# A change to a kernel

A Trainium2 kernel in raw Bass. Each change is traced through the code before it is run; then its result is given, and at the end why.

## The inputs

From the reference program:

~~~python
D_MODEL = 1024
BATCH = 1
SEQ = 1024
DEPTH = 2
DEC_BATCH = 8
DEC_SEQ = 4
PAST_LEN = 256
PAGE_SIZE = 128
NSA_HEADS = 8
NSA_KV_HEADS = 2
HEAD_DIM = 64
NSA_WIDTH = NSA_HEADS * HEAD_DIM
NSA_HG = NSA_HEADS // NSA_KV_HEADS
CMP_BLOCK = 32
CMP_HIDDEN = 2 * HEAD_DIM
SEL_BLOCK = 64
TOP_N = 16
WINDOW = 512
Q_BLOCK = 128
FORCE_BONUS = 1.0e4
ROPE_THETA = 10000.0
SSD_HEADS = 16
SSD_HEAD_DIM = 64
SSD_INNER = SSD_HEADS * SSD_HEAD_DIM
SSD_GROUPS = 2
SSD_STATE = 128
SSD_CONV = 4
SSD_CONV_CH = SSD_INNER + 2 * SSD_GROUPS * SSD_STATE
SSD_CHUNK = 64
GLA_HEADS = 4
GLA_DK = 128
GLA_DV = 256
GLA_KEY_WIDTH = GLA_HEADS * GLA_DK
GLA_VAL_WIDTH = GLA_HEADS * GLA_DV
GLA_GATE_RANK = 16
GLA_TAU = 16.0
GLA_CHUNK = 32
N_EVEN = (DEPTH + 1) // 2
N_ODD = DEPTH // 2
EVEN_SPLIT = [NSA_WIDTH, 3 * NSA_HEADS, 6 * NSA_KV_HEADS * HEAD_DIM, NSA_WIDTH,
              SSD_INNER, SSD_CONV_CH, SSD_HEADS]
EVEN_IN = sum(EVEN_SPLIT)
MIX_EVEN = NSA_WIDTH + SSD_INNER
F32 = jnp.float32
~~~

The reference program's inputs, by name, type and shape:

~~~text
x_prompt: float32 [1, 1024, 1024]
x_sample: float32 [8, 4, 1024]
c_prompt: float32 [1, 1024]
c_sample: float32 [8, 1024]
cache_nsa: float32 [1, 20, 128, 4, 2, 64]
cache_nsa_win: float32 [1, 8, 256, 2, 2, 64]
state_ssd_conv: float32 [1, 8, 3, 1536]
state_ssd: float32 [1, 8, 16, 64, 128]
state_gla: float32 [1, 8, 4, 128, 256]
page_table: int32 [8, 2]
norm_w: float32 [2, 1024]
w_mod: float32 [2, 1024, 3072]
b_mod: float32 [2, 3072]
w_in_even: float32 [1, 1024, 4392]
w_out_even: float32 [1, 1536, 1024]
nsa_cmp_pe: float32 [1, 2, 32, 64]
nsa_cmp_w1: float32 [1, 2, 2048, 128]
nsa_cmp_w2: float32 [1, 2, 128, 64]
ssd_conv_w: float32 [1, 4, 1536]
ssd_conv_b: float32 [1, 1536]
ssd_dt_bias: float32 [1, 16]
ssd_a_log: float32 [1, 16]
ssd_d: float32 [1, 16]
ssd_norm_w: float32 [1, 1024]
w_in_odd: float32 [1, 1024, 3088]
gla_w_gate2: float32 [1, 16, 512]
gla_b_gate: float32 [1, 512]
gla_norm_w: float32 [1, 256]
w_out_odd: float32 [1, 1024, 1024]
final_norm_w: float32 [1024]
~~~

## The kernel

This version passes the check below. Parts that the changes do not touch are left out, as marked.

~~~python
from contextlib import ExitStack
import numpy as np
import concourse.bass as bass
from concourse import mybir
F32 = mybir.dt.float32
F32R = mybir.dt.float32r
BF16 = mybir.dt.bfloat16
I32 = mybir.dt.int32
ALU = mybir.AluOpType
ACT = mybir.ActivationFunctionType
AX = mybir.AxisListType
P = 128
D = 1024
KD = D // P
TP = 1024
DB, DS = 8, 4
TS = DB * DS
# ... lines 18 to 24 left out
H, G, HD = 8, 2, 64
HG = H // G
CB = 32
NCP = TP // CB
NCS = PAST // CB
# ... lines 30 to 58 left out
B_WIDTH = 864
def shape_constants():
# ... lines 61 to 92 left out
    half = HD // 2
# ... lines 94 to 114 left out
def bank(e, b, n=512):
    return e.ps[:, b, 0:n]
def mm(nc, out, lhsT, rhs, start, stop):
    return nc.tensor.matmul(out, lhsT, rhs, start=start, stop=stop, skip_group_check=True)
def make_link(eng, sem, count):
    def link(ins):
        count[0] += 1
        ins.then_inc(sem, 1)
        eng.wait_ge(sem, count[0])
# ... lines 124 to 132 left out
def load_mod_half(eng, e, l, kind, half, buf, sem):
    s = kind * D + half * 512
    eng.dma_start(buf, e.w_mod[l, :, s:s + 512].rearrange("(k p) n -> p k n", p=P)).then_inc(sem, 16)
def mod_products(nc, e, buf, b):
    for k in range(KD):
        for j in range(4):
            last = mm(nc, e.ps[32 * j:32 * (j + 1), b, 0:P], e.cT[:, 9 * k:9 * k + 32], buf[:, k, j * P:(j + 1) * P], k == 0, k == KD - 1)
    return last
def mod_turn(nc, e, mrow, b, at):
    for half in range(2):
        last = nc.tensor.transpose(e.ps[:, b, at + half * P:at + (half + 1) * P], mrow[:, half, :], e.ident)
    return last
def mod_finish(nc, e, link, l, kind, b, at):
    s = VEC["b_mod"][0] + 24 * l + 8 * kind
    out = e.mod[:, l, 8 * kind:8 * kind + 8, :]
    link(nc.vector.tensor_tensor(out, e.ps[:, b, at:at + 256].rearrange("p (f c) -> p f c", c=32)[:, :, 0:9], e.vec[:, s:s + 8][:, :, None].broadcast_to([P, 8, 9]), ALU.add))
    if kind == 1:
        s = VEC["norm_w"][0] + 8 * l
        link(nc.vector.scalar_tensor_tensor(out, out, 1.0, e.vec[:, s:s + 8][:, :, None].broadcast_to([P, 8, 9]), ALU.add, ALU.mult))
def load_attn_w(eng, e, w, sem, cols):
    s, n = cols
    eng.dma_start(w[:, :, 0:n], e.w_in_even[0].rearrange("(k p) n -> p k n", p=P)[:, :, s:s + n]).then_inc(sem, 16)
def block_load(nc, e, hT):
    with ExitStack() as ctx:
# ... lines 157 to 159 left out
        wm = sb("w_mod_rows", [P, 2, KD, D])
# ... lines 161 to 163 left out
        mrow, masks = sb("mod_rows", [P, 2, P]), sb("mask_rows", [P, B_WIDTH])
        consts_in, masks_in, c_in, vec_in = (new_sem(nc, s) for s in ("consts_in", "masks_in", "c_in", "vec_in"))
        x_in = [new_sem(nc, f"x_in{m}") for m in range(NT)]
        wmod_in = [[new_sem(nc, f"w_mod_in{i}{half}") for half in range(2)] for i in range(2)]
        names = ("x_transposed", "h_copied_dve", "h_copied_act", "c_vec_transposed", "c_T_ready", "c_T_zeroed", "mod_done", "mod_rows_ready", "mod_turned", "mod_taken",
                 "x_squared", "x_var", "x_std", "x_scaled", "ss_zeroed")
        xt_done, copied_dve, copied_act, cv_done, c_ready, c_zeroed, mod_done, mod_rows, mod_turned, mod_taken, squared, var_ready, std_ready, scaled, ss_zeroed = \
            (new_sem(nc, s) for s in names)
        BATCHES = ((0, 4), (4, NT))
        with nc.Block() as block:
# ... lines 174 to 190 left out
            def _(pool):
                nc.gpsimd.memset(cT[:, 9 * KD:], 0.0).then_inc(c_zeroed, 1)
                nc.gpsimd.memset(ss[:, :], 1.0).then_inc(ss_zeroed, 1)
                for name, src in (("b_mod", e.b_mod.rearrange("l (f p) -> (l f) p", p=P)),
# ... lines 195 to 201 left out
                    pool.dma_start(vrows[s:t, :], src).then_inc(vec_in, 16)
# ... lines 203 to 207 left out
            def _(pe):
# ... lines 209 to 215 left out
                nc.tensor.transpose(e.ps[:, 5, NVEC:NVEC + NCW], wrows[:, :], e.ident[0:NCW, 0:NCW]).then_inc(cv_done, 1)
                for m in range(NT):
                    r = rows(m)
                    pe.wait_ge(scaled, m + 1)
                    for half in range(2):
                        if m >= 2:
                            pe.wait_ge((copied_dve, copied_act)[half], m - 1)
# ... lines 223 to 228 left out
                for i in range(2):
                    if i:
                        pe.wait_ge(mod_rows, i)
                    for half in range(2):
                        pe.wait_ge(wmod_in[i][half], 16)
# ... lines 234 to 238 left out
                    mod_turn(nc, e, mrow, 4, 0).then_inc(mod_turned, 1)
            @block.scalar
            def _(act):
# ... lines 242 to 249 left out
                def copies(a, b):
                    for m in range(a, b):
                        act.wait_ge(xt_done, 2 * m + 2)
                        nc.scalar.copy(hT[:, 4:8, m * P:m * P + rows(m)], e.ps[:, 2 * (m % 2) + 1, :].rearrange("p (k t) -> p k t", k=4)[:, :, 0:rows(m)]).then_inc(copied_act, 1)
# ... lines 254 to 260 left out
                for i in range(2):
# ... lines 262 to 264 left out
                    nc.scalar.copy(mrow[:, :, :], e.ps[:, 6:8, 0:P]).then_inc(mod_rows, 1)
                act.wait_ge(mod_taken, 2)
                act.wait_ge(copied_dve, NT)
                act.wait_ge(copied_act, NT)
# ... lines 269 to 271 left out
            def _(dve):
                link = make_link(dve, e.dve_step, e.dve_n)
                for x, (a, b) in enumerate(BATCHES):
# ... lines 275 to 281 left out
                    for m in range(a, b):
                        r = rows(m)
                        nc.vector.tensor_scalar(xin[0:r, m, :], xin[0:r, m, :], ss[0:r, m:m + 1], None, ALU.mult).then_inc(scaled, 1)
                for m in range(NT):
                    dve.wait_ge(xt_done, 2 * m + 1)
                    nc.vector.tensor_copy(hT[:, 0:4, m * P:m * P + rows(m)], e.ps[:, 2 * (m % 2), :].rearrange("p (k t) -> p k t", k=4)[:, :, 0:rows(m)]).then_inc(copied_dve, 1)
# ... lines 288 to 294 left out
                dve.wait_ge(copied_dve, NT)
                dve.wait_ge(copied_act, NT)
# ... lines 297 to 311 left out
def load_page(sp, e, A, numbers, i):
    number = sp.value_load(numbers[0:1, i:i + 1], min_val=0, max_val=NPOOL - 1)
    src = e.cache_nsa[0][bass.ds(number, 1), :, :, :, :].rearrange("n t a g d -> (n t) (a g d)")
    sp.dma_start(page_slot(A, i)[:, 0:512], src).then_inc(A.page_in[i % 4], 16)
    sp.dma_start(page_slot(A, i)[:, 512:768], e.cache_nsa_win[0, i // NPG, (i % NPG) * PAGE:(i % NPG + 1) * PAGE].rearrange("t a g d -> t (a g d)")).then_inc(A.page_in[i % 4], 16)
def block_attn_proj(nc, e, hT, A):
    cols = ATTN_COLS
    with ExitStack() as ctx:
# ... lines 320 to 334 left out
        def bank_freed(eng, g):
            c, x = g // NT, g % NT
            if x == 0:
                eng.wait_ge(part_ready, c + 1)
            elif c == 0:
                eng.wait_ge(q_freed, x)
            else:
                eng.wait_ge(kv_freed, (c - 1) * NT + x)
        with nc.Block() as block:
            @block.sync
            def _(sp):
# ... lines 346 to 356 left out
                for hh in range(HG):
                    for g in range(G):
                        sp.dma_start(A.w_za[:, :, hh * P + g * HD:hh * P + (g + 1) * HD], wv[:, :, (g * HG + hh) * HD:(g * HG + hh + 1) * HD]).then_inc(A.w_za_in, 16)
# ... lines 360 to 372 left out
            def _(pe):
# ... lines 374 to 404 left out
                nc.tensor.transpose(e.ps[:, 6, 0:2 * CB], per[:, :, :].rearrange("p a d -> p (a d)"), e.ident[0:2 * CB, 0:2 * CB]).then_inc(pe_ready, 1)
# ... lines 406 to 416 left out
            def _(act):
                def parts(c):
                    act.wait_ge(proj_done, c * NT + 1)
                    nc.scalar.copy(part[:, c % 2, 0:cols[c][1]], e.ps[:, c * NT % 4, 0:cols[c][1]]).then_inc(part_ready, 1)
# ... lines 421 to 429 left out
                for m in range(NT):
                    src, r = projected(1, m), rows(m)
                    nc.scalar.activation(A.gates[0:r, m, :], src[:, 0:24], ACT.Sigmoid)
                    nc.scalar.copy(A.kvrow[0:r, m, 0:384], src[:, 24:408]).then_inc(kv_freed, 1)
# ... lines 434 to 438 left out
                for m in range(NT):
                    src = projected(2, m)
                    nc.scalar.copy(A.kvrow[0:rows(m), m, 384:768], src[:, 0:384]).then_inc(kv_freed, 1)
                for m in range(NT):
# ... lines 443 to 445 left out
                    nc.scalar.copy(A.KT[:, :, at:at + r], e.ps[:, 6 + i % 2, 0:256].rearrange("p (j t) -> p j t", j=2)[:, :, 0:r]).then_inc(tr_act, 1)
            @block.vector
            def _(dve):
# ... lines 449 to 484 left out
                for m in range(NTP):
# ... lines 486 to 488 left out
                    src = e.ps[:, 4 + i % 2, 0:256].rearrange("p (v n c) -> p v n c", v=2, c=CB)
# ... lines 490 to 509 left out
Z_GROUPS = [(hh, c) for c in range(len(CHUNKS)) for hh in range(HG)]
Z_EARLY = 8
def z_product(nc, e, A, x, bank):
    hh, c = Z_GROUPS[x]
    s, n = CHUNKS[c]
    for k in range(KD):
        last = mm(nc, e.ps[:, bank, 0:n], A.w_za[:, k, hh * P:(hh + 1) * P], A.hT[:, k, s:s + n], k == 0, k == KD - 1)
    return last
def z_silu(nc, e, A, x, bank):
    hh, c = Z_GROUPS[x]
    s, n = CHUNKS[c]
    return nc.scalar.activation(A.oT[:, hh, s:s + n], e.ps[:, bank, 0:n], ACT.Silu)
def block_past(nc, e, A):
    NP = DB * NPG
    with ExitStack() as ctx:
# ... lines 525 to 536 left out
        with nc.Block() as block:
# ... lines 538 to 557 left out
            def _(pe):
                for i in range(NP):
# ... lines 560 to 563 left out
                    for j in range(4):
                        s = (0, 128, 256, 512)[j]
                        at = j % 2 * P
                        last = nc.tensor.transpose(e.ps[:, i % 2 + 2 * (j // 2), at:at + P], page_slot(A, i)[:, s:s + P], e.ident)
# ... lines 568 to 592 left out
                for g in range(G):
                    for h in range(HG):
# ... lines 595 to 601 left out
            def _(act):
                for i in range(NP):
                    act.wait_ge(tr_done, i + 1)
                    nc.scalar.copy(A.KT[:, :, TP + i * P:TP + (i + 1) * P], e.ps[:, 2 + i % 2, 0:256].rearrange("p (j t) -> p j t", j=2)).then_inc(tr_act, 1)
# ... lines 606 to 618 left out
            def _(dve):
                for i in range(NP):
                    dve.wait_ge(tr_done, i + 1)
                    out = A.cmpT[:, :, TP + i * P:TP + (i + 1) * P].rearrange("p v (n c) -> p v n c", c=CB)
                    src = e.ps[:, i % 2, 0:256].rearrange("p (v n c) -> p v n c", v=2, c=CB)
                    nc.vector.tensor_tensor(out, src, A.peT[:, :].rearrange("p (v c) -> p v c", v=2)[:, :, None, :].broadcast_to([P, 2, 4, CB]),
# ... lines 625 to 628 left out
                for h in range(HG):
# ... lines 630 to 634 left out
def block_attn_samples(nc, e, A):
    NK = PAST + TS
    with ExitStack() as ctx:
        def sb(name, shape, dt=F32):
            return ctx.enter_context(nc.sbuf_tensor(name, shape, dt))
        QS = sb("q_block_diagonal", [P, DB, G, HG * DS])
        p, pc = sb("p_samples", [P, 2, 2, NK]), sb("p_cmp_samples", [P, 2, NCS])
        pT, pcT = sb("p_T_samples", [P, 2, 2, 384]), sb("p_cmp_T_samples", [NCS, 2, P])
# ... lines 643 to 650 left out
        with nc.Block() as block:
            @block.sync
            def _(sp):
# ... lines 654 to 656 left out
                for i in range(DB * NPG):
                    number = sp.value_load(numbers[0:1, i:i + 1], min_val=0, max_val=NPOOL - 1)
                    src = e.cache_nsa[0][bass.ds(number, 1), :, :, :, :].rearrange("n t a g d -> (n t) (a g d)")
                    sp.dma_start(vpast[:, i, 0:128], src[:, 384:512]).then_inc(vpast_in, 16)
                for f in range(2):
                    for br in range(3):
                        for b in range(4):
                            src = e.g_save.rearrange("(b t) (a h) -> b a h t", t=DS, a=3)[4 * f + b, br].rearrange("h (t x) -> h t x", x=1)
                            sp.dma_start(grow[32 * b:32 * (b + 1), f, br:br + 1], src, allow_slow_non_contiguous=True).then_inc(g_in, 16)
# ... lines 666 to 675 left out
            def _(pe):
# ... lines 677 to 691 left out
                for f in range(2):
                    pe.wait_ge(p_ready, f + 1)
                    pe.wait_ge(z_taken, 2 * (f + 1))
                    for br in range(2):
                        for j, (s, n) in enumerate(((0, P), (P, P), (PAST, TS))):
                            nc.tensor.transpose(e.ps[0:n, 4 * f + 2 + br, j * P:(j + 1) * P], p[:, f, br, s:s + n], e.ident)
                    nc.tensor.transpose(e.ps[0:NCS, 4 * f + 2, 384:512], pc[:, f, :], e.ident).then_inc(pt_done, 1)
                pe.wait_ge(vpast_in, 16 * (DB * NPG + 1))
                for f in range(2):
# ... lines 701 to 703 left out
                    for br in range(2):
                        out = e.ps[:, 4 * f + 1, (br + 1) * P:(br + 2) * P]
                        mm(nc, out, pT[0:TS, f, br, PAST:384], A.kvrow[0:TS, NTP, (384, 640)[br]:(512, 768)[br]], True, False)
                        for b in range(4):
                            for n in range(NPG):
                                last = mm(nc, out[32 * b:32 * (b + 1)], pT[:, f, br, n * P + 32 * b:n * P + 32 * (b + 1)],
# ... lines 710 to 724 left out
            def _(dve):
# ... lines 726 to 737 left out
                for f in range(2):
                    dve.wait_ge(pt_done, f + 1)
                    for br in range(2):
                        nc.vector.tensor_copy(pT[:, f, br, 0:PAST], e.ps[:, 4 * f + 2 + br, 0:PAST])
                        nc.vector.tensor_copy(pT[0:TS, f, br, PAST:384], e.ps[0:TS, 4 * f + 2 + br, PAST:384])
# ... lines 743 to 763 left out
def attention_units():
    units = []
    for i in range(NTP):
        units.append(("cmp", i, 0, 0))
        units += [("att", i, br, hh) for br in range(2) for hh in range(HG)]
    return units
SAMPLES_AT = 8
LATE_MODS = ((0, 2), (1, 0), (1, 1), (1, 2))
def block_attn_prompt(nc, e, A, S):
# ... lines 773 to 780 left out
    for i in range(NTP):
        closes[at["cmp", i, 0, 0]] = (i, 0)
        closes[at["att", i, 0, HG - 1]] = (i, 1)
        closes[at["att", i, 1, HG - 1]] = (i, 2)
    lows, counts, banks, before, small = [], [], [], [], 0
    for n, (kind, i, br, hh) in enumerate(units):
# ... lines 787 to 798 left out
    jobs = {6 + 8 * j: j for j in range(2 * len(LATE_MODS))}
    groups, slot, engine_of, order_of, totals, closing, job_group = {}, 0, [], [], [0, 0], {}, {}
    for n, u in enumerate(units):
        blocks = [(0, g) for g in range(G)] if u[0] == "cmp" else [(b, g) for b in range(counts[n]) for g in range(G)]
        groups[n] = []
        for x in range(0, len(blocks), 4):
            eng = len(engine_of) % 2
            groups[n].append((len(engine_of), slot % 8, blocks[x:x + 4]))
            slot += 1
            engine_of.append(eng)
            totals[eng] += 1
            order_of.append(totals[eng])
        for f in fins[n]:
            closing[f] = len(engine_of)
            engine_of.append(1)
            totals[1] += 1
            order_of.append(totals[1])
        if n == SAMPLES_AT:
            sample_group = len(engine_of)
            engine_of.append(0)
            totals[0] += 1
            order_of.append(totals[0])
        if n in jobs:
            job_group[jobs[n]] = len(engine_of)
            for eng in (1, 0) if jobs[n] in (3, 5) else (1,):
                engine_of.append(eng)
                totals[eng] += 1
                order_of.append(totals[eng])
    with ExitStack() as ctx:
        def sb(name, shape, dt=F32):
            return ctx.enter_context(nc.sbuf_tensor(name, shape, dt))
        p, pT = sb("p_att", [P, 2, G, 1024]), sb("p_T_att", [P, 8, 512])
        scaled, coefT = sb("o_scaled", [P, 2, 3, 512]), sb("coef_T", [P, 2, 512])
        mx, neg = sb("row_max_cmp", [P, 2, H]), sb("neg_max_att", [P, 4, G])
        den, coef = sb("den_att", [P, 2, 3, H]), sb("coef_att", [P, 2, 3, H])
        wm, mrow = sb("w_mod_late", [P, KD, 512]), sb("mod_rows_late", [P, 2, P])
        wm_in, gates_saved = new_sem(nc, "w_mod_late_in"), new_sem(nc, "gates_saved")
        o_smp_in = new_sem(nc, "o_samples_in")
        names = ("scores", "neg_ready", "p_ready", "turned", "copied_dve", "copied_act", "pv_done", "coef_ready", "o_scaled", "o_joined")
# ... lines 838 to 844 stand in the diff
        with nc.Block() as block:
            @block.sync
            def _(sp):
                for g in range(G):
                    dst = A.o_smp[:, :].rearrange("p (h g d) -> p h g d", h=HG, g=G)[:, :, g, :]
                    sp.dma_start(dst, e.o_save[:, g * HG * HD:(g + 1) * HG * HD].rearrange("t (h d) -> t h d", d=HD)).then_inc(o_smp_in, 16)
                for f in range(2):
                    load_w_ssd(sp, e, S, f)
                for j in range(2 * len(LATE_MODS)):
# ... lines 854 to 856 left out
                    load_mod_half(sp, e, l, kind, j % 2, wm[:, :, :], wm_in)
                    if kind == 2:
                        wait_copied(sp, job_group[j])
                        for q in range(4):
                            s = j % 2 * 512 + q * P
                            sp.dma_start(e.gate_save[l, :, s:s + P], mrow[32 * q:32 * q + 9, j % 2, :]).then_inc(gates_saved, 16)
                sp.wait_ge(gates_saved, 16 * 16)
            @block.tensor
            def _(pe):
# ... lines 866 to 877 stand in the diff
                        pe.wait_ge(p_ready, heads_done[before[n]])
                    tok = slice(i * P, (i + 1) * P)
                    if kind == "cmp":
                        mask = e.B["cmp"][:, i * NCP:(i + 1) * NCP][:, None, :].broadcast_to([P, HG, NCP])
                        for g in range(G):
                            mm(nc, e.ps[:, banks[n][g][0], 0:HG * NCP].rearrange("p (h n) -> p h n", h=HG), e.identb, mask, True, False)
                        for h in range(HG):
                            for g in range(G):
                                half = slice(g * HD, (g + 1) * HD)
                                last = mm(nc, e.ps[:, banks[n][g][0], h * NCP:(h + 1) * NCP], A.QT[half, h, tok], A.kccT[half, 0:NCP], False, True)
                    else:
# ... lines 889 to 893 left out
                        for c in range(-(-nb // 4)):
# ... lines 895 to 897 left out
                            for g in range(G):
                                half = slice(g * HD, (g + 1) * HD)
                                last = mm(nc, e.ps[:, banks[n][g][c], 0:nc_ * P], A.QT[half, hh, tok], A.KT[half, br, start:start + nc_ * P], not masked, True)
                    last.then_inc(s_done, 1)
                def turn(n, some):
# ... lines 903 to 930 stand in the diff
                            for h in range(HG):
                                for half in range(G):
                                    last = mm(nc, e.ps[half * HD:(half + 1) * HD, bank, h * P:(h + 1) * P], A.vcd[:, half, h * HD:(h + 1) * HD],
                                              pT[:, s, half * P:(half + 1) * P], True, True)
                            continue
                        for x, (b, half) in enumerate(blocks):
                            v = (384, 640)[br] + half * HD
                            last = mm(nc, e.ps[half * HD:(half + 1) * HD, bank, hh * P:(hh + 1) * P], A.kvrow[:, lows[n] + b, v:v + HD],
                                      pT[:, s, x * P:(x + 1) * P], b == 0, b == counts[n] - 1)
                    last.then_inc(pv_done, 1)
# ... lines 941 to 949 stand in the diff
                    if n + 1 < len(units):
                        scores(n + 1)
                    turn(n, groups[n])
                    if n:
                        values(n - 1)
# ... lines 955 to 960 left out
                    if n in jobs:
                        mod_job(jobs[n])
            @block.scalar
            def _(act):
                def head_exp(n, g):
                    kind, i, br, hh = units[n]
# ... lines 967 to 969 left out
                        nc.scalar.activation(c, c, ACT.Exp).then_inc(p_ready, 1)
                    else:
                        h = g * HG + hh
                        nc.scalar.activation(p[:, n % 2, g, 0:counts[n] * P], head_scores(n, g), ACT.Exp, bias=neg[:, n % 4, g:g + 1],
                                             accum_out=den[:, i % 2, br + 1, h:h + 1]).then_inc(p_ready, 1)
# ... lines 975 to 987 stand in the diff
                    for x in range(max(len(mine), len(heads))):
                        if x < len(mine):
                            copy_group(mine[x])
                        if x < len(heads):
                            head_exp(n + 1, heads[x])
                    for f in fins[n] if n >= 0 else []:
                        copy_coef(*f)
                    if n in jobs:
                        j = jobs[n]
                        g = job_group[j]
# ... lines 998 to 1004 stand in the diff
                for i in range(NTP):
                    o = scaled[:, i % 2, 0, :]
                    pool.wait_ge(o_scaled, 3 * i + 2)
                    link(nc.gpsimd.tensor_tensor(o, o, scaled[:, i % 2, 1, :], ALU.add))
                    pool.wait_ge(o_scaled, 3 * i + 3)
                    link(nc.gpsimd.tensor_tensor(o, o, scaled[:, i % 2, 2, :], ALU.add))
                    z = A.oT[:, :, i * P:(i + 1) * P]
                    nc.gpsimd.tensor_tensor(z, z, o.rearrange("p (h t) -> p h t", h=HG), ALU.mult).then_inc(o_joined, 1)
            @block.vector
            def _(dve):
                link = make_link(dve, e.dve_step, e.dve_n)
                def head_max(n, g):
                    kind, i, br, hh = units[n]
                    dve.wait_ge(s_done, n + 1)
                    if kind == "cmp":
                        b = banks[n][0][0]
                        sc = e.ps[:, b:b + 2, 0:HG * NCP].rearrange("p g (h n) -> p g h n", h=HG)
                        top = mx[:, i % 2, :].rearrange("p (g h) -> p g h", g=G)
                        link(nc.vector.tensor_reduce(top, sc, AX.X, ALU.max))
                        nc.vector.tensor_tensor(p[:, n % 2, 0, 0:H * NCP].rearrange("p (g h n) -> p g h n", g=G, h=HG), sc,
                                                top[:, :, :, None].broadcast_to([P, G, HG, NCP]), ALU.subtract).then_inc(neg_ready, 1)
                    else:
                        nc.vector.tensor_reduce(neg[:, n % 4, g:g + 1], head_scores(n, g), AX.X, ALU.max, negate=True).then_inc(neg_ready, 1)
# ... lines 1028 to 1034 stand in the diff
                    dve.wait_ge(p_ready, heads_done[n])
                    if kind == 0:
                        link(nc.vector.tensor_reduce(c, p[:, n % 2, 0, 0:H * NCP].rearrange("p (h n) -> p h n", h=H), AX.X, ALU.add))
                        link(nc.vector.reciprocal(c, c))
                    else:
# ... lines 1040 to 1043 left out
                        last = nc.vector.tensor_scalar(c, c, e.F["valid"], None, ALU.mult)
                    last.then_inc(coef_ready, 1)
                def scale(i, kind):
                    q = 3 * i + kind
                    dve.wait_ge(pv_done, at["cmp", i, 0, 0] + 1 if kind == 0 else at["att", i, kind - 1, HG - 1] + 1)
# ... lines 1049 to 1055 stand in the diff
                    for x in range(max(len(mine), len(heads))):
                        if x < len(heads):
                            head_max(n + 1, heads[x])
                        if x < len(mine):
                            copy_group(mine[x])
                    if n in closes:
                        close(n)
                    for f in fins[n] if n >= 0 else []:
                        scale(*f)
# ... lines 1065 to 1075 stand in the diff
def load_w_ssd(sp, e, S, f):
    s = SSD_COLS[f]
    sp.dma_start(S.w[:, f % 2, :, :], e.w_in_even[0, :, s:s + P].rearrange("(k p) n -> p k n", p=P)).then_inc(S.w_in[f % 2], 16)
def block_ssd_proj(nc, e, hT, S):
    NF = len(SSD_COLS)
    with ExitStack() as ctx:
# ... lines 1082 to 1096 left out
        with nc.Block() as block:
# ... lines 1098 to 1109 left out
            def _(pe):
# ... lines 1111 to 1125 left out
                def last_rows(b):
# ... lines 1127 to 1130 left out
                    for f in range(4 * b, 4 * b + 4):
                        last = nc.tensor.transpose(e.ps[0:27, 6 + b % 2, (f % 4) * P:(f % 4 + 1) * P], cv[:, f, :], e.ident)
# ... lines 1133 to 1147 left out
                for f in range(KC):
                    last = nc.tensor.transpose(e.ps[:, 6, f * 24:(f + 1) * 24], prow[:, f * P:(f + 1) * P], e.ident[0:24, 0:24])
# ... lines 1150 to 1160 left out
            def _(act):
                def high_h(c):
                    s, n = CHUNKS[c]
                    for k in (0, 4):
                        nc.scalar.copy(hhi[:, k:k + 4, s:s + n], hT[:, k:k + 4, s:s + n]).then_inc(h_high, 1)
                def high_w(f):
# ... lines 1167 to 1169 left out
                    nc.scalar.copy(whi[:, f % 2, :, :], w[:, f % 2, :, :]).then_inc(w_high, 1)
# ... lines 1171 to 1173 left out
                for c, (s, n) in enumerate(CHUNKS):
                    act.wait_ge(part_done, c + 1)
                    nc.scalar.copy(dtp[:, s:s + n], e.ps[:, 3 + c, 0:n]).then_inc(part_ready, 1)
# ... lines 1177 to 1186 left out
                for f in range(NF):
# ... lines 1188 to 1192 left out
                    for c, (s, n) in enumerate(CHUNKS):
# ... lines 1194 to 1197 left out
                        elif c < 2:
                            nc.scalar.copy(raw[:, f % 2, 3 + s:3 + s + n], e.ps[:, g % 6, 0:n]).then_inc(taken, 1)
                        else:
                            nc.scalar.copy(raw[:, f % 2, 3 + s:3 + TP], e.ps[:, g % 6, 0:LAST])
                            nc.scalar.copy(raws[:, f % 2, :, 3:3 + DS], e.ps[:, g % 6, LAST:n].rearrange("p (b t) -> p b t", t=DS)).then_inc(taken, 1)
                        if c == 0 and 1 <= f <= KC:
                            silu(f - 1)
                    if KC < f <= KC + 3:
                        b = f - KC - 1
                        act.wait_ge(cv_turned, b + 1)
                        nc.scalar.copy(cvrow[:, b * 512:(b + 1) * 512], e.ps[0:27, 6 + b % 2, :]).then_inc(cv_copied, 1)
# ... lines 1209 to 1270 left out
def block_ssd_scan(nc, e, S):
# ... lines 1272 to 1277 left out
    with ExitStack() as ctx:
# ... lines 1279 to 1297 left out
        names = ("state_in", "dta_wide", "c_masked", "exps_in", "exps_out", "L_in", "L_out", "W_ready", "x_in", "b_masked", "x_ready", "nat_decayed", "nat_ready",
                 "intra", "inter", "y_gated", "squared", "summed", "var", "std", "scaled", "turned")
# ... lines 1300 to 1321 left out
        before = {}
        for n, ui in enumerate(order):
            before[ui] = [[x for x in order[:n] if b in uses[x]][-1] for b in uses[ui] if any(b in uses[x] for x in order[:n])]
        with nc.Block() as block:
# ... lines 1326 to 1340 left out
            def _(pe):
# ... lines 1342 to 1352 left out
                for u, i in order:
                    b = unit(u, i)
                    tok = slice(i * P, (i + 1) * P)
                    if u == "sp":
                        for x in range(2):
                            for q in range(4):
                                mm(nc, e.ps[row(q), b, x * P:(x + 1) * P], S.convT[:, 2 * q + x, tok_s], e.ident, True, True)
                            for q in range(4):
                                mm(nc, e.ps[row(q), b, 256 + x * P:256 + (x + 1) * P], S.zT[:, 2 * q + x, tok_s], e.ident, True, True)
                        for q in range(4):
                            mm(nc, e.ps[row(q), b + 1, 0:P], S.convT[:, 8 + q // 2, tok_s], e.ident, True, True)
# ... lines 1364 to 1366 left out
                        for x, (w, v) in enumerate(((e.F["trib"][0:R, :], dta), (e.F["oneb"][0:R, :], dta), (e.ident[0:R, 0:R], xd))):
# ... lines 1368 to 1380 left out
                    if u == "st":
                        if i % 2 == 0:
                            pe.wait_ge(s_in, 16 * (i + 2))
                        for j in range(8):
                            last = nc.tensor.transpose(e.ps[:, b + j // 4, (j % 4) * P:(j % 4 + 1) * P], nat[i][:, j, :], e.ident)
# ... lines 1386 to 1464 left out
            def _(act):
                def copies(i):
                    act.wait_ge(done["cb"], i + 1)
                    nc.scalar.copy(bt[:, i % 2, :], e.ps[:, pair[("cb", i)] + 1, 0:256]).then_inc(taken["cb", "act"], 1)
# ... lines 1469 to 1471 left out
                    nc.scalar.copy(xsb[:, i % 3, :].rearrange("p (b n) -> p b n", b=2), both("xs", i)).then_inc(taken["xs", "act"], 1)
# ... lines 1473 to 1477 left out
                def gate_rows(i):
                    act.wait_ge(done["z"], i + 1)
                    nc.scalar.copy(zs[:, i % 2, :].rearrange("p (b n) -> p b n", b=2), both("z", i)).then_inc(taken["z", "act"], 1)
# ... lines 1481 to 1487 left out
                def sample_copies():
                    act.wait_ge(done["sp"], 1)
                    nc.scalar.copy(xz[:, :], e.ps[:, pair["sp", 0], :]).then_inc(x_in, 1)
# ... lines 1491 to 1507 left out
                nc.scalar.copy(zs[:, 0, :].rearrange("p (b n) -> p b n", b=2), both("out", 0)).then_inc(taken["out", "act"], 1)
                for b in range(DB):
# ... lines 1510 to 1515 left out
                    nc.scalar.copy(hbT[b % 2].rearrange("p (b n) -> p b n", b=2), both("st", b)).then_inc(taken["st", "act"], 1)
# ... lines 1517 to 1678 left out
def block_out_rows(nc, e, name, W, mix, K, l, by_head, h2):
    with ExitStack() as ctx:
# ... lines 1681 to 1693 left out
        w_high, w_rest_dve, w_rest_pool, mix_high, mix_rest, done, gate_ready, scaled, x_ready, squared, var_ready, std_ready, normed, turned, put_act, put_dve = \
# ... lines 1695 to 1698 left out
        with nc.Block() as block:
            @block.sync
            def _(sp):
                def load_x(m):
                    src = x_rows(e, m) if l == 0 else e.x_save[m * P:m * P + rows(m), :]
                    sp.dma_start(x[0:rows(m), m % 3, :], src).then_inc(x_in[m % 3], 16)
# ... lines 1705 to 1742 left out
            def _(pe):
# ... lines 1744 to 1775 left out
                for m in range(2, NT):
                    wait_mix(m)
                    pe.wait_ge(scaled, m - 1)
# ... lines 1779 to 1786 left out
            def _(act):
                def high(m):
                    if m >= 2:
                        act.wait_ge(done, m - 1)
                    for a, b in parts:
                        nc.scalar.copy(mhi[:, m % 2, a:b, 0:rows(m)], mix(a, b)[:, :, tok(m)]).then_inc(mix_high, 1)
                high(0)
                high(1)
                for k in range(K):
                    act.wait_ge(w_in[k], 32 if k < by_head else 16)
                    nc.scalar.copy(whi[:, k, :], w[:, k, :]).then_inc(w_high, 1)
# ... lines 1798 to 1815 left out
            def _(pool):
# ... lines 1817 to 1821 left out
                for m in range(NT - 1):
                    r = rows(m)
                    pool.wait_ge(scaled, m + 1)
# ... lines 1825 to 1827 left out
            def _(dve):
# ... lines 1829 to 1835 left out
                def put(m):
# ... lines 1837 to 1841 left out
                    else:
                        hs = sample_view(h2[:, :, TP:T])
                        for i in range(2):
                            src = e.ps[:, b + i, :].rearrange("p (j t) -> p j t", j=4)[:, :, 0:TS].rearrange("p j (b t) -> p j b t", t=DS)
# ... lines 1846 to 1860 left out
                for m in range(NT):
# ... lines 1862 to 1870 left out
                    nc.vector.tensor_tensor(y[0:r, m % 2, :].rearrange("p (b n) -> p b n", b=2), e.ps[0:r, b:b + 2, :], g.rearrange("p (b n) -> p b n", b=2), ALU.mult).then_inc(scaled, 1)
                    if m + 2 < NT:
                        rest(m + 2)
                    if m == NT - 1:
                        dve.wait_ge(scaled, NT)
# ... lines 1876 to 1888 left out
def layer_even(nc, e, hT):
    e.g_save = nc.dram_tensor("gates_save", [TS, 3 * H], F32, kind="Internal").ap()
    e.o_save = nc.dram_tensor("o_save", [TS, H * HD], F32, kind="Internal").ap()
    early = ExitStack()
    A = Env()
    with nc.sbuf_tensor("w_z_a", [P, KD, 512], F32, side="right") as A.w_za:
        pass
    A.w_za_in, A.page_in = nc.alloc_semaphore("w_z_a_in"), [nc.alloc_semaphore(f"page_in{i}") for i in range(4)]
# ... lines 1897 to 1902 left out
        A.hT, A.oT = hT, oT
# ... lines 1904 to 1950 left out
def block_gla_proj(nc, e, h2, Q):
# ... lines 1952 to 1954 left out
    with ExitStack() as ctx:
# ... lines 1956 to 1962 left out
        A, E = sb("gate_sums", [P, 2, T]), sb("gate_tmp", [P, 2, T])
# ... lines 1964 to 1976 left out
        with nc.Block() as block:
# ... lines 1978 to 2003 left out
            def _(pe):
# ... lines 2005 to 2018 left out
                def fold(c):
                    g = c * NT + NT - 1
                    pe.wait_ge((v_act, v_dve)[g % 2], g // 2 + 1)
                    mm(nc, e.ps[32 * c:32 * (c + 1), 4, 0:256], e.ident[0:TS, 0:TS], vpart[:, c % 2, :], True, True).then_inc(v_folded, 1)
# ... lines 2023 to 2063 left out
            def v_copy(eng, copy, g, sem_):
                c, m = g // NT, g % NT
                eng.wait_ge(v_done, g + 1)
                if m == NT - 1 and c >= 2:
                    eng.wait_ge(v_folded, c - 1)
                out = Q.V[:, m, 256 * c:256 * (c + 1)] if m < NTP else vpart[:, c % 2, :]
                copy(out, e.ps[0:rows(m), g % 4, 0:256]).then_inc(sem_, 1)
            @block.scalar
            def _(act):
                def high_h(m):
                    nc.scalar.copy(hhi[:, :, tok(m)], h2[:, :, tok(m)]).then_inc(h_high, 1)
                def high_v(c):
                    for j in range(2):
# ... lines 2077 to 2079 left out
                        nc.scalar.copy(wv_hi[:, c % 2, 4 * j:4 * j + 4, :], wv[:, c % 2, 4 * j:4 * j + 4, :]).then_inc(v_high, 1)
                def high_qk(n):
# ... lines 2082 to 2084 left out
                    nc.scalar.copy(qk_w[n % 2][2][:, :, :], qk_w[n % 2][0][:, :, :]).then_inc(q_high, 1)
                def glr_copy(c):
                    s, n = CHUNKS[c]
                    act.wait_ge(glr_done, c + 1)
                    nc.scalar.copy(glrT[:, s:s + n], e.ps[:, 5 + c, 0:n]).then_inc(glr_ready, 1)
# ... lines 2090 to 2143 left out
                nc.scalar.copy(Q.V[:, NTP, 0:256], e.ps[:, 4, 0:256]).then_inc(v_put, 1)
# ... lines 2145 to 2175 left out
            def _(dve):
# ... lines 2177 to 2199 left out
                def take(n, c):
                    (j, h), (s, w), g = ORDER[n], CHUNKS[c], 3 * n + c
                    src = e.ps[:, g % 5, 0:w]
                    dve.wait_ge(qk_done, g + 1)
                    dve.wait_ge(exp_ready, 3 * h + 1 + 2 * j)
                    if j == 0:
                        nc.vector.scalar_tensor_tensor(Q.QK[:, 0, h, s:s + w], src, LK ** -0.5, E[:, h % 2, s:s + w], ALU.mult, ALU.mult).then_inc(qk_taken, 1)
                    else:
                        nc.vector.tensor_tensor(Q.QK[:, 1, h, s:s + w], src, A[:, h % 2, s:s + w], ALU.mult)
                        nc.vector.tensor_tensor(Q.KH[:, h, s:s + w], src, Q.KH[:, h, s:s + w], ALU.mult).then_inc(qk_taken, 1)
# ... lines 2210 to 2237 left out
def block_gla_scan(nc, e, h2, Q):
    NC = P // LC
    NS = 2 * NC
    with ExitStack() as ctx:
# ... lines 2242 to 2265 left out
        with nc.Block() as block:
# ... lines 2267 to 2388 left out
            def _(act):
                def rows_copied(i):
# ... lines 2391 to 2393 left out
                    nc.scalar.copy(kr[:, i % 2, :, :], e.ps[:, 1, :].rearrange("p (h d) -> p h d", h=LH)).then_inc(kr_ready, 1)
# ... lines 2395 to 2539 left out
def build(nc, a, outs):
# ... lines 2541 to 2551 left out
    e.x_save = nc.dram_tensor("x_save", [T, D], F32, kind="Internal").ap()
# ... lines 2553 to 2556 left out
        e.ps = ctx.enter_context(nc.psum_tensor("banks", [P, 8, 512], F32))
        e.kf, e.kb = sb("const_f32", [P, F_WIDTH]), sb("const_bf16", [P, B_WIDTH], BF16)
        e.ident = e.kf[:, 0:P]
# ... lines 2560 to 2609 left out
~~~

## The check

Each version is built for the chip and then run in the instruction-level simulator with its race detector on. The run must end, and the outputs must be finite and agree with the reference within bounds. A version can fail by a data race, a semaphore race, a deadlock, NaN or inf, wrong values, a read of memory that it has not written, or a refusal by the build. The simulator fills memory that was never written with NaN and refuses most reads of bytes that still belong to an earlier tile.

## Change 1, to the kernel above

~~~diff
--- before.py
+++ after.py
@@ -838,7 +838,8 @@
         s_done, neg_ready, p_ready, t_done, copied_dve, copied_act, pv_done, coef_ready, o_scaled, o_joined = \
             (new_sem(nc, "att_" + s) for s in names)
         def wait_copied(eng, g):
-            eng.wait_ge((copied_dve, copied_act)[engine_of[g]], order_of[g])
+            if g >= 0:
+                eng.wait_ge((copied_dve, copied_act)[engine_of[g]], order_of[g])
         def head_scores(n, g):
             b = banks[n][g]
             return e.ps[:, b[0]:b[-1] + 1, :].rearrange("p b n -> p (b n)")[:, 0:counts[n] * P]
@@ -866,12 +867,12 @@
                 def mod_job(j):
                     g = job_group[j]
                     pe.wait_ge(wm_in, 16 * (j + 1))
-                    wait_copied(pe, g - 2)
-                    mod_products(nc, e, wm, 4 + g % 2).then_inc(t_done, 1)
+                    wait_copied(pe, g - 3)
+                    mod_products(nc, e, wm, 4 + g % 3).then_inc(t_done, 1)
                     if j in (3, 5):
                         wait_copied(pe, g)
-                        wait_copied(pe, g - 1)
-                        mod_turn(nc, e, mrow, 4 + (g + 1) % 2, 0).then_inc(t_done, 1)
+                        wait_copied(pe, g - 2)
+                        mod_turn(nc, e, mrow, 4 + (g + 1) % 3, 0).then_inc(t_done, 1)
                 def scores(n):
                     kind, i, br, hh = units[n]
                     if before[n] is not None:
@@ -903,28 +904,28 @@
                     kind, i, br, hh = units[n]
                     pe.wait_ge(p_ready, heads_done[n])
                     for g, s, blocks in some:
-                        if g >= 2:
-                            wait_copied(pe, g - 2)
+                        if g >= 3:
+                            wait_copied(pe, g - 3)
                         for x, (b, half) in enumerate(blocks):
                             src = p[:, n % 2, 0, half * P:(half + 1) * P] if kind == "cmp" else p[:, n % 2, half, b * P:(b + 1) * P]
-                            last = nc.tensor.transpose(e.ps[:, 4 + g % 2, x * P:(x + 1) * P], src, e.ident)
+                            last = nc.tensor.transpose(e.ps[:, 4 + g % 3, x * P:(x + 1) * P], src, e.ident)
                         last.then_inc(t_done, 1)
                 def turn_coef(i, kind):
                     g = closing[i, kind]
                     pe.wait_ge(coef_ready, 3 * i + kind + 1)
-                    wait_copied(pe, g - 2)
+                    wait_copied(pe, g - 3)
                     for hh in range(HG):
                         for half in range(G):
                             h = half * HG + hh
                             c = coef[:, i % 2, kind, h:h + 1].broadcast_to([P, HD])
-                            last = mm(nc, e.ps[half * HD:(half + 1) * HD, 4 + g % 2, hh * P:(hh + 1) * P], c, e.ident, True, True)
+                            last = mm(nc, e.ps[half * HD:(half + 1) * HD, 4 + g % 3, hh * P:(hh + 1) * P], c, e.ident, True, True)
                     last.then_inc(t_done, 1)
                 def values(n):
                     kind, i, br, hh = units[n]
                     q = 3 * i + (0 if kind == "cmp" else 1 + br)
-                    bank = 6 + q % 2
-                    if q >= 2 and hh == 0:
-                        pe.wait_ge(o_scaled, q - 1)
+                    bank = 7
+                    if q and hh == 0:
+                        pe.wait_ge(o_scaled, q)
                     for g, s, blocks in groups[n]:
                         wait_copied(pe, g)
                         if kind == "cmp":
@@ -941,9 +942,9 @@
                 def turn_samples():
                     g = sample_group
                     pe.wait_ge(o_smp_in, 16 * G)
-                    wait_copied(pe, g - 2)
+                    wait_copied(pe, g - 3)
                     for hh in range(HG):
-                        last = nc.tensor.transpose(e.ps[:, 4 + g % 2, hh * TS:(hh + 1) * TS], A.o_smp[:, hh * P:(hh + 1) * P], e.ident[0:TS, 0:TS])
+                        last = nc.tensor.transpose(e.ps[:, 4 + g % 3, hh * TS:(hh + 1) * TS], A.o_smp[:, hh * P:(hh + 1) * P], e.ident[0:TS, 0:TS])
                     last.then_inc(t_done, 1)
                 scores(0)
                 for n in range(len(units)):
@@ -975,13 +976,13 @@
                 def copy_group(grp):
                     g, s, blocks = grp
                     act.wait_ge(t_done, g + 1)
-                    nc.scalar.copy(pT[:, s, 0:len(blocks) * P], e.ps[:, 4 + g % 2, 0:len(blocks) * P]).then_inc(copied_act, 1)
+                    nc.scalar.copy(pT[:, s, 0:len(blocks) * P], e.ps[:, 4 + g % 3, 0:len(blocks) * P]).then_inc(copied_act, 1)
                 def copy_coef(i, kind):
                     g, q = closing[i, kind], 3 * i + kind
                     act.wait_ge(t_done, g + 1)
                     if q >= 2:
                         act.wait_ge(o_scaled, q - 1)
-                    nc.scalar.copy(coefT[:, q % 2, :], e.ps[:, 4 + g % 2, :]).then_inc(copied_act, 1)
+                    nc.scalar.copy(coefT[:, q % 2, :], e.ps[:, 4 + g % 3, :]).then_inc(copied_act, 1)
                 for n in range(-1, len(units)):
                     mine = [grp for grp in groups[n] if engine_of[grp[0]] == 1] if n >= 0 else []
                     heads = [] if n + 1 == len(units) else [0] if units[n + 1][0] == "cmp" else [0, 1]
@@ -998,7 +999,7 @@
                         act.wait_ge(t_done, g + 1)
                         if j == 2:
                             act.wait_ge(gates_saved, 16 * 8)
-                        nc.scalar.copy(mrow[:, j % 2, :], e.ps[:, 4 + g % 2, 0:P]).then_inc(copied_act, 1)
+                        nc.scalar.copy(mrow[:, j % 2, :], e.ps[:, 4 + g % 3, 0:P]).then_inc(copied_act, 1)
             @block.gpsimd
             def _(pool):
                 link = make_link(pool, e.pool_step, e.pool_n)
@@ -1028,7 +1029,7 @@
                 def copy_group(grp):
                     g, s, blocks = grp
                     dve.wait_ge(t_done, g + 1)
-                    nc.vector.tensor_copy(pT[:, s, 0:len(blocks) * P], e.ps[:, 4 + g % 2, 0:len(blocks) * P]).then_inc(copied_dve, 1)
+                    nc.vector.tensor_copy(pT[:, s, 0:len(blocks) * P], e.ps[:, 4 + g % 3, 0:len(blocks) * P]).then_inc(copied_dve, 1)
                 def close(n):
                     i, kind = closes[n]
                     c = coef[:, i % 2, kind, :]
@@ -1049,7 +1050,7 @@
                     wait_copied(dve, closing[i, kind])
                     if i >= 2 and kind == 0:
                         dve.wait_ge(o_joined, i - 1)
-                    nc.vector.tensor_tensor(scaled[:, i % 2, kind, :], e.ps[:, 6 + q % 2, :], coefT[:, q % 2, :], ALU.mult).then_inc(o_scaled, 1)
+                    nc.vector.tensor_tensor(scaled[:, i % 2, kind, :], e.ps[:, 7, :], coefT[:, q % 2, :], ALU.mult).then_inc(o_scaled, 1)
                 for n in range(-1, len(units)):
                     mine = [grp for grp in groups[n] if engine_of[grp[0]] == 0] if n >= 0 else []
                     heads = [] if n + 1 == len(units) else [0] if units[n + 1][0] == "cmp" else [0, 1]
@@ -1065,11 +1066,11 @@
                     if n == SAMPLES_AT:
                         dve.wait_ge(t_done, sample_group + 1)
                         z = A.oT[:, :, TP:T]
-                        nc.vector.tensor_tensor(z, e.ps[:, 4 + sample_group % 2, 0:HG * TS].rearrange("p (h t) -> p h t", h=HG), z, ALU.mult).then_inc(copied_dve, 1)
+                        nc.vector.tensor_tensor(z, e.ps[:, 4 + sample_group % 3, 0:HG * TS].rearrange("p (h t) -> p h t", h=HG), z, ALU.mult).then_inc(copied_dve, 1)
                     if n in jobs and jobs[n] in (3, 5):
                         g = job_group[jobs[n]] + 1
                         dve.wait_ge(t_done, g + 1)
-                        mod_finish(nc, e, link, 1, jobs[n] // 2 - 1, 4 + g % 2, 0)
+                        mod_finish(nc, e, link, 1, jobs[n] // 2 - 1, 4 + g % 3, 0)
                         dve.sem_inc(copied_dve, 1)
     end_block(nc)
 SSD_COLS = [E_XBC + f * P for f in range(KC)] + [E_ZB + f * P for f in range(8)]
~~~

### Trace

1. The diff in order.
- `wait_copied` gains `if g >= 0`.
- `mod_job`: products go to bank `4 + g % 3` after `wait_copied(pe, g - 3)`; the turn waits for `g` and `g - 2` and goes to `4 + (g + 1) % 3`.
- `turn`, `turn_coef`, `turn_samples`: bank `4 + g % 3`, wait on `g - 3`.
- `values`: bank 7 only, `if q and hh == 0: pe.wait_ge(o_scaled, q)`.
- ScalarE `copy_group`, `copy_coef` and the `mrow` copy, and VectorE `copy_group`, `scale`, the sample product and `mod_finish`, read the new banks.
- No shape, SBUF buffer or semaphore is added.

2. Does every reader use its writer's bank? Group g is written at `4 + g % 3` by `turn`, `turn_coef`, `turn_samples` or `mod_products`, and read at `4 + g % 3` in both `copy_group`s, `copy_coef`, the `mrow` copy and the sample product. The mod turn writes `4 + (g + 1) % 3`; VectorE sets `g = job_group[...] + 1` and passes `4 + g % 3`, the same bank. `values` writes 7 and `scale` reads `e.ps[:, 7, :]`. No use of `% 2` on a bank remains in the printed hunks.

3. Is a ring bank free when rewritten? Groups 0, 1, 2 take banks 4, 5, 6; group 3 returns to bank 4 and waits for group 0. `wait_copied` takes the engine from `engine_of[g]` and the count from `order_of[g]`, so it waits for exactly that copy. The copy's increment is attached to the reading instruction, which the Trainium skill's PSUM page says fires on completion. In a paired job with g = 40, the products wait for 37 and take bank 5. The turn is group 41 in bank 6, whose last user was 38 = `g - 2`. The next group, 42, waits for 39 and takes bank 4. These are consistent.

4. Is the VectorE half of a paired job safely counted? `mod_finish` runs its reads through `link`, which waits for completion, and then comes `dve.sem_inc(copied_dve, 1)`. The bank is not released while it is being read.

5. Was some other buffer guarded by the tighter `g - 2` wait? The candidate is `pT`, with eight slots. A unit has at most 8 blocks times 2 halves, 16 blocks, so 4 groups. `turn(n)` is issued after `values(n - 2)`, and a copy of unit n waits on `t_done` of its own transposes. Matmuls complete in program order on TensorE, so the reads by `values(n - 2)` are over by then. Units n-1 and n fill at most 8 slots. `mrow` is similar: ScalarE rewrites a half only after a later job's `t_done`, which follows the turn that read it. `coefT` keeps `act.wait_ge(o_scaled, q - 1)`. Nothing leaned on the old distance.

6. Negative indices. `turn` keeps its own test, `if g >= 3`. The first closing group is the sensitive one. Unit 0 is "cmp" with two blocks, so it is group 0. Query tile 0 should have one key block, so unit 1 would be one group, number 1. If `fins[1]` holds (0, 0), closing is 2 and `g - 3` is -1. Unguarded, Python would take the last entry of `engine_of` and PE would wait for the final copy, a hang. The guard closes that, and bank 6 has no earlier user in this block. `sample_group` comes after unit 8 and the first job after unit 6, so both indices are above 3.

7. Bank 7 alone: can data be overwritten before scaling? For q = 0 no wait is needed. q = 1 (unit 1, hh 0) waits for `o_scaled` 1, the scale of q = 0. q = 2 waits for 2, and unit 9 (cmp, hh 0, q = 3) waits for 3. The last, q = 23, waits for 23. VectorE increments once per `scale`, in q order, and `scale` itself waits on `pv_done` of the kind's last unit. Writes and reads of bank 7 alternate, with no collision.

8. Does this stricter wait close a cycle? Let n0 be the last unit of kind q-1. Its values run in PE trip n0+1, and `values(n0 + 1)` in trip n0+2 waits for its scale. That scale needs `turn_coef` of q-1 on PE. PE prints `values(n - 1)` ahead of lines 955 to 960, which are left out and would hold the `turn_coef` call. So `fins` must place q-1 no later than trip n0+1; at n0+2 PE would wait for something it issues afterwards.

9. The lines that fill `fins` (within 773 to 780) are left out. The old code gives a bound: `wait_copied(pe, g - 2)` in `turn_coef` had no guard, so closing[0, 0] was at least 2, which rules out `fins[0]`. At `fins[1]` closing is 2, and at `fins[2]` it would be 3. The new guard is needed only for a closing of 2, since jobs, samples and `turn` do not need it. This points to trip n0+1, without proving it.

10. With n0+1, the cycle is followed through n0 = 4 (i = 0, br 0), next q = 2. PE trip 5: `scores(6)`, `turn(5)`, `values(4)`, `turn_coef(0, 1)`. VectorE trip 5: `head_max(6)` needs those scores; copies of unit 5; `scale(0, 1)` needs `pv_done` 5 and the coefficient copy. ScalarE trip 5: copies, `head_exp(6)`, `copy_coef`, whose `o_scaled` threshold is q-1 = 0 at q = 1, so it is skipped. PE trip 6: `scores(7)`, `turn(6)`, then `values(5)` waits for `o_scaled` 2, which VectorE reaches without any PE work beyond trip 5. No cycle here.

11. A heavier trip, i = 7, br 0, with four groups per unit. In PE trip n0+2 the fourth transpose group waits for the first group of the same unit. Its copy belongs to trip n0+2 of VectorE or ScalarE. VectorE gets there after `scale` in trip n0+1, which needs only earlier PE work. Its first task there, `head_max(n0 + 3)`, needs scores issued ahead of `turn(n0 + 2)`. For `i >= 2` the scale of kind 0 also waits for `o_joined` i-1, which GpSimd reaches from the scales of i-2. All of these run forward.

12. Accumulation and unwritten data. In bank 7 each hh uses its own 128 columns and the halves use different quadrants; heads run one after another, so a `start` clears bits of finished columns only. Bank 6 as a ring bank gets transposes, single matmuls and `mod_products` with `k == 0` as start, the four outputs lying in four quadrants. Each copy reads only columns its group wrote: `len(blocks) * P`, all 512 for coefficients, 0:P for the mod rows.

13. Weighing: bank rotation, release counts and the single PV bank agree in all printed lines. The riskiest access is `values` writing bank 7, closed by `pe.wait_ge(o_scaled, q)`; the residual danger is a deadlock if the unseen `fins` trails by two units, which the added guard argues against. A pass is forecast.

Verdict before the run: it passes the check (chance of passing: 86 in 100).

### Result

The version passed the check. It also gave the right result on a Trainium2 chip.

## Why change 1 passed

A near version deadlocked:

~~~text
DeadlockException: Deadlock detected!
simulate(): machine quiescent with 65 timeline(s) still parked — deadlock:
  core 0 I-2545: parked on SemWait { wait: SyncWait { sync_type: semaphore, id: 133, ant_name: Some("att_copied_act"), wait_mode: sem_ge_imm, wait_value: Some(6), wait_reg: None }, receive_overhead_ns: 0 }
  core 0 I-2617: parked on SemWait { wait: SyncWait { sync_type: semaphore, id: 133, ant_name: Some("att_copied_act"), wait_mode: sem_ge_imm, wait_value: Some(114), wait_reg: None }, receive_overhead_ns: 29 }
[cut]
~~~

From that version to this one:

~~~diff
--- before.py
+++ after.py
@@ -839,5 +839,6 @@
             (new_sem(nc, "att_" + s) for s in names)
         def wait_copied(eng, g):
-            eng.wait_ge((copied_dve, copied_act)[engine_of[g]], order_of[g])
+            if g >= 0:
+                eng.wait_ge((copied_dve, copied_act)[engine_of[g]], order_of[g])
         def head_scores(n, g):
             b = banks[n][g]
~~~

The easiest place to break is the first closing group. The old distance was two: `wait_copied(pe, g - 2)` in `turn_coef`, unguarded. At a closing of 2 it named group 0. The new distance of three names -1. `turn` tests `if g >= 3` itself; `turn_coef` has no test, so the new `if g >= 0` inside `wait_copied` is what protects it. The wait may be skipped because group 2 is the first user of bank 6 in the ring.

Without that line Python's negative index takes the last entry of `engine_of` and `order_of`. The near version's only difference is this guard, and its message shows waits on `att_copied_act` for 114 and 6. Likely 114 is the last entry: TensorE waiting for a copy that depends on its own later work. Likely 6 is the sync queue waiting in `wait_copied(sp, job_group[j])` for job 0's copy, which never comes. The message does not name the engines.

Bank 7 alone holds because `pe.wait_ge(o_scaled, q)` makes each new kind wait until the previous one is scaled, and that scale needs only earlier TensorE work. The deciding rule, a negative list index, comes from the code. The chip result was also right.

The trace in hindsight. Step 6 decided it, with step 9: the guard matters at a closing of 2, where `g - 3` is -1. Steps 6, 9 and 10 rested partly on the left-out `fins` lines. The near version's deadlock supports the closing of 2, and the pass settles that the stricter `o_scaled` wait makes no cycle.

Step 5 is false on `mrow` for jobs 2 and 3: "which follows the turn that read it". Jobs 0 and 1 have no turn (`if j in (3, 5)`); DMAs to `e.gate_save` read those halves, and `act.wait_ge(gates_saved, 16 * 8)` at j == 2 guards the rewrite. The conclusion stands.

The bank numbers of step 3 (40 to 5, 41 to 6, 42 to 4) and the q values of step 7 recount correctly.

To carry over. When a ring of banks grows and its release wait looks further back, compute the index for the first users: a negative Python index silently counts from the end of the list (-1 is the last entry), and an engine may then wait for work that depends on itself.
